# A change to a kernel

A Trainium2 kernel in Tile. Each change is traced through the code before it is run; then its result is given, and at the end why.

## The inputs

From the reference program:

~~~python
D_MODEL = 1024
BATCH = 1
SEQ = 1024
DEPTH = 1
HEAD_DIM = 64
N_ATTN_HEADS = 8
N_DELTA_HEADS = 8
ATTN_WIDTH = N_ATTN_HEADS * HEAD_DIM
DELTA_WIDTH = N_DELTA_HEADS * HEAD_DIM
MIX_WIDTH = ATTN_WIDTH + DELTA_WIDTH
DILATED_BRANCHES = ((128, 1), (512, 4), (2048, 16))
PAD_UNIT = 2048
N_BUCKETS = 32
MAX_DISTANCE = 2048
CONV_WIDTH = 4
CHUNK = 64
D_FF = (8 * D_MODEL + 3 * 256 - 1) // (3 * 256) * 256
IN_WIDTH = 3 * ATTN_WIDTH + 4 * DELTA_WIDTH + 2 * N_DELTA_HEADS
EPS = 1e-6
NEG_INF = -1e30
kernel_name = 'hybrid_dilated_attn_gated_deltanet_block'
_drawn_inputs = setup_inputs
def setup_inputs(seed: int = 0) -> dict:
    key = jax.random.key(seed)
    ks = jax.random.split(key, 20)
    f32 = jnp.float32
    def nrm(k, shape, scale):
        return jax.random.normal(k, shape, f32) * scale
    dt = jnp.exp(jax.random.uniform(ks[9], (DEPTH, N_DELTA_HEADS), f32,
                                    minval=math.log(1e-3), maxval=math.log(1e-1)))
    return {
        'x': nrm(ks[0], (BATCH, SEQ, D_MODEL), 1.0),
        'c': nrm(ks[1], (BATCH, D_MODEL), 1.0),
        'w_ada': nrm(ks[2], (DEPTH, D_MODEL, 6 * D_MODEL), 0.5 * D_MODEL ** -0.5),
        'b_ada': nrm(ks[3], (DEPTH, 6 * D_MODEL), 0.02),
        'norm_attn_g': 1.0 + nrm(ks[4], (DEPTH, D_MODEL), 0.05),
        'w_in': nrm(ks[5], (DEPTH, D_MODEL, IN_WIDTH), D_MODEL ** -0.5),
        'rel_bias': nrm(ks[6], (N_BUCKETS, N_ATTN_HEADS), 0.5),
        'conv_w': nrm(ks[7], (DEPTH, CONV_WIDTH, 3 * DELTA_WIDTH), CONV_WIDTH ** -0.5),
        'a_log': jnp.log(jax.random.uniform(ks[8], (DEPTH, N_DELTA_HEADS), f32, minval=1.0, maxval=16.0)),
        'dt_bias': dt + jnp.log(-jnp.expm1(-dt)),
        'delta_norm_g': 1.0 + nrm(ks[10], (DEPTH, HEAD_DIM), 0.05),
        'w_out': nrm(ks[11], (DEPTH, MIX_WIDTH, D_MODEL), MIX_WIDTH ** -0.5),
        'norm_ffn_g': 1.0 + nrm(ks[12], (DEPTH, D_MODEL), 0.05),
        'w_gate': nrm(ks[13], (DEPTH, D_MODEL, D_FF), D_MODEL ** -0.5),
        'w_up': nrm(ks[14], (DEPTH, D_MODEL, D_FF), D_MODEL ** -0.5),
        'w_down': nrm(ks[15], (DEPTH, D_FF, D_MODEL), D_FF ** -0.5),
        'final_norm_g': 1.0 + nrm(ks[16], (D_MODEL,), 0.05),
    }
def setup_inputs(seed=0):
    import zlib
    import numpy as np
    out = dict(_drawn_inputs(seed))
    spreads = {}
    factors = {'b_ada': 2.762,
     'norm_attn_g': 4.117,
     'rel_bias': 3.551,
     'delta_norm_g': 7.742,
     'norm_ffn_g': 4.118}
    for name, (base, spread) in spreads.items():
        noise = np.random.default_rng([zlib.crc32(name.encode()), seed]).standard_normal(out[name].shape)
        drawn = base * np.exp(spread * noise) if base else spread * noise
        out[name] = __import__('jax').numpy.asarray(drawn.astype(out[name].dtype))
    for name, factor in factors.items():
        out[name] = (out[name] * factor).astype(out[name].dtype)
    return out
~~~

## The kernel

This version passes the check below. Parts that the changes do not touch are left out, as marked.

~~~python
import math
from contextlib import ExitStack
import numpy as np
import concourse.bass as bass
import concourse.tile as tile
from concourse import mybir
from concourse.masks import make_identity
F32 = mybir.dt.float32
F32R = mybir.dt.float32r
AF = mybir.ActivationFunctionType
ALU = mybir.AluOpType
AX = mybir.AxisListType
PSUM = bass.MemoryType.PSUM
DRAM = bass.MemoryType.DRAM
P = 128
T = 1024
D = 1024
KT = D // P
TB = T // P
HALF = 512
FT = 22
SKEW = 4
TCB = 2
MODS = 2.0
EARLY = 1
EPS = 1e-6
BIG = 1e30
WSLOT = 544
def build(tc, I, out):
# ... lines 30 to 32 left out
    def pool(name, side="left", bufs=1, space=None):
        st = ExitStack()
        kw = {} if space is None else {"space": space}
        p = st.enter_context(
            tc.tile_pool(name=name, bufs=bufs, side=side, reuse_waits="tile", **kw)
        )
        return p, st
    cp = op(tc.tile_pool(name="cp", bufs=1))
    dr = op(tc.tile_pool(name="dr", bufs=1, space=DRAM))
    def const(shape, name, dt=F32):
        return cp.tile(shape, dt, name=name, tag=name)
    def urgent():
        return tc.high_priority(offset=6000)
# ... lines 46 to 60 left out
    def small(name, shape, src):
        t = const(shape, name)
        nc.sync.dma_start(t, src)
        return t
# ... lines 65 to 69 left out
    hh = [ph.tile([P, T], F32R, name=f"hh{k}", tag=f"hh{k}") for k in range(KT)]
    hl = [ph.tile([P, T], F32R, name=f"hl{k}", tag=f"hl{k}") for k in range(KT)]
    pg, spg = pool("pg", space=PSUM)
    def psb(name, tag, bufs):
        return pg.tile([P, HALF], F32, name=name, tag=tag, bufs=bufs)
    def gbank(name):
        return psb(name, "g", 2)
    def sbank(name):
        return psb(name, "s", 2)
    def tbank(name):
        return psb(name, "t", 2)
    def abank(name):
        return psb(name, "a", 1)
    def ybank(name):
        return psb(name, "y", 1)
    def start(name, tag, shape=None, dt=F32):
        n = {"xp": 2, "qk": 4, "lu": 5, "o": 2, "VN": 2, "R": 1, "tc": 2}.get(tag, 2)
        return pd.tile(shape or [P, T], dt, name=name, tag=tag, bufs=n)
    acc = start("acc", "kd")
    sqs = [start(f"sq{i}", "qd") for i in range(2)]
    ca = start("ca", "kt")
    nc.sync.dma_start(ca, I["c"].to_broadcast([P, D]))
# ... lines 92 to 98 left out
    def mod_load(i):
        was[i] = start(f"wa{i}", "qk")
        nc.sync.dma_start(was[i], I["wadaT"][i * P : (i + 1) * P])
    def mod_tile(i):
        if i not in was:
            mod_load(i)
        wa = was.pop(i)
        nc.vector.tensor_tensor_reduce(
            out=wa, in0=wa, in1=ca, scale=1.0, scalar=bada[:, i : i + 1],
            op0=ALU.mult, op1=ALU.add, accum_out=mod[:, i : i + 1],
        )
    def spread(ps, cols, name, tile_):
        n = cols.shape[1]
        parts = []
        for i in range(2):
            c = cp.tile([P, 4], F32R, name=f"sc{i}_{name}", tag=f"spc{i}", bufs=2)[:, 0:n]
# ... lines 115 to 126 left out
    def wsplit(src, n, name, eng=None, hurry=True):
        raw = wp.tile([P, slot], F32, name=f"wr_{name}", tag="wr", bufs=3)
        hi = wp.tile([P, slot], F32R, name=f"wh_{name}", tag="wh", bufs=5)
        lo = wp.tile([P, slot], F32R, name=f"wl_{name}", tag="wl", bufs=5)
        with urgent() if hurry else ExitStack():
            nc.sync.dma_start(raw[:, :n], src)
            nc.scalar.copy(hi[:, :n], raw[:, :n])
            (eng or nc.gpsimd).tensor_tensor(
                out=lo[:, :n], in0=raw[:, :n], in1=hi[:, :n].bitcast(F32), op=ALU.subtract
            )
        return hi, lo
    first = [b(f"f{j}") for j, b in enumerate([gbank] * 2 + [sbank] * 2 + [tbank] * 2 + [abank, ybank])]
    ws = {}
    def first_mm(bank, k):
        hf, j = bank // 4, bank % 4
        cs, w0 = slice(hf * HALF, (hf + 1) * HALF), slice(j * P, (j + 1) * P)
        for n_, (a, b) in enumerate(((ws[k][0], hh), (ws[k][1], hh), (ws[k][0], hl))):
            nc.tensor.matmul(
                first[bank], a[:, w0], b[k][:, cs], start=(k == 0 and n_ == 0), stop=(k == KT - 1 and n_ == 2)
            )
    wf = [start(f"wf{j}", ("dt", "xp")[j // 2], [P, 2, HALF]) for j in range(3)]
    wf = [wf[k // 2][:, k % 2] for k in range(5)]
    wf += [wp.tile([P, WSLOT], F32, name=f"wf{k}", tag="wr", bufs=3)[:, 0:HALF] for k in range(5, 8)]
    xts = [start(f"xt{k}", "lu" if k < 5 else ("vb" if k < 7 else "kd")) for k in range(KT)]
    def x_load(k):
        if k >= AHEAD:
            nc.vector.tensor_copy(xts[k][:, 0:1], G1[:, k - AHEAD : k - AHEAD + 1])
        nc.sync.dma_start(xts[k], I["xT"][k * P : (k + 1) * P])
    def w_load(k):
        nc.sync.dma_start(wf[k], I["wfirst"][k])
    AHEAD = 3
    def loads(k):
        mod_load(8 + k)
        x_load(k)
        w_load(k)
        if k > 0:
            mod_load(k - 1)
# ... lines 164 to 166 left out
    def shift(k):
        mod_tile(k)
        wr = wf[k]
        if k == 0:
            nc.vector.tensor_scalar(out=bacc, in0=wr, scalar1=mod[:, 0:1], scalar2=None, op0=ALU.mult)
        else:
            nc.vector.scalar_tensor_tensor(
                out=bacc, in0=wr, scalar=mod[:, k : k + 1], in1=bacc, op0=ALU.mult, op1=ALU.add
            )
    def square(k):
        sq = acc if k == 0 else sqs[k % 2]
        nc.scalar.activation(sq, xts[k], AF.Square)
        if k > 0:
            nc.gpsimd.tensor_tensor(out=acc, in0=acc, in1=sq, op=ALU.add)
    for k in range(KT):
        if k + 2 < KT:
# ... lines 183 to 186 left out
        hi = wp.tile([P, WSLOT], F32R, name=f"wh_f{k}", tag="wh", bufs=5)
        lo = wp.tile([P, WSLOT], F32R, name=f"wl_f{k}", tag="wl", bufs=5)
# ... lines 189 to 192 left out
        nc.vector.scalar_tensor_tensor(
            out=G1[:, k : k + 1], in0=mod[:, 8 + k : 9 + k], scalar=1.0, in1=ga[:, k : k + 1],
            op0=ALU.add, op1=ALU.mult,
        )
        for hf in range(2):
# ... lines 198 to 212 left out
    def first_end(bank):
        for k in range(KT - 3, KT):
            first_mm(bank, k)
        if bank < 2:
            for i in range(2):
                t = start(f"fr{bank}_{i}", ("o", "cs")[bank], [P, 256])
                nc.scalar.copy(t, first[bank][:, 256 * i : 256 * i + 256])
                raw.append(t)
# ... lines 221 to 231 left out
    for hf in range(2):
        if hf == 1:
            ps = gbank("rsb")
        for i in range(2):
            b = 4 * hf + 2 * i
            cs = slice(256 * i, 256 * i + 256)
            spread(ps[:, cs], r8[:, b : b + 2], f"n1_{b}", lambda n, j: start(n, ("VN", "R")[j], [P, 2, P], F32R))
            nc.scalar.copy(rs[:, b * P : b * P + 256], ps[:, cs])
    chain.__exit__(None, None, None)
# ... lines 241 to 247 left out
    R_d = dr.tile([8, 1152], F32, name="R_d")
    Rb_d = dr.tile([8, P, 1152], F32, name="Rb_d")
    for c0, c1 in ((0, 256), (256, 512), (512, 1024)):
        cs = slice(c0, c1)
        for k in range(KT):
            xt = xts[k]
            if k % 3 < 2:
# ... lines 255 to 258 left out
                nc.vector.scalar_tensor_tensor(
                    out=hl[k][:, cs], in0=xt[:, cs], scalar=mod[:, k : k + 1], in1=hh[k][:, cs].bitcast(F32),
                    op0=ALU.add, op1=ALU.subtract,
                )
            else:
# ... lines 264 to 272 left out
    for j in range(4):
# ... lines 274 to 283 left out
        nc.gpsimd.tensor_scalar(
            out=xp, in0=xp, scalar1=1.0, scalar2=fb[:, j : j + 1], op0=ALU.mult, op1=ALU.add
        )
        xps.append(xp)
# ... lines 288 to 293 left out
    class _:
        qk = dr.tile([8, P, T], F32, name="qk_d")
        va = dr.tile([TB, P, 512], F32, name="va_d")
        zg = dr.tile([2, TB, P, 256], F32, name="zg_d")
        G = dr.tile([64, P], F32, name="G_d")
        bp = dr.tile([2, 32, P], F32, name="bp_d")
        lt = dr.tile([2, P, 1024], F32, name="lt_d")
        tn = dr.tile([2, P, 1024], F32, name="tn_d")
        yd = dr.tile([6, P, T], F32, name="yd_d")
        cv = dr.tile([4, P, T], F32, name="cv_d")
        pj = dr.tile([6, P, T], F32, name="pj_d")
        R = Rb_d
        x2 = dr.tile([KT, P, T], F32, name="x2_d")
        xp = dr.tile([KT, P, T], F32, name="xp_d")
    def conv(ci, xp, dst):
        nc.scalar.activation(dst, xp, AF.Copy, scale=cw[:, ci, 3:4])
        for s_ in range(1, 4):
            nc.vector.scalar_tensor_tensor(
                out=dst[:, s_:T], in0=xp[:, 0 : T - s_], scalar=cw[:, ci, 3 - s_ : 4 - s_], in1=dst[:, s_:T],
                op0=ALU.mult, op1=ALU.add,
            )
        nc.scalar.activation(dst, dst, AF.Silu)
    kd, qd = {}, {}
    def gemm(ps, slabs, mh, ml, cs):
        n = len(slabs) * 4 * 3
        i = 0
        for (wh, wl), k0 in slabs:
            for k4 in range(4):
                w0 = slice(k4 * P, (k4 + 1) * P)
                for a, b in ((wh, mh), (wh, ml), (wl, mh)):
                    nc.tensor.matmul(ps, a[:, w0], b[k0 + k4][:, cs], start=(i == 0), stop=(i == n - 1))
                    i += 1
                yield 0.64
    def proj_d(col, name, evac):
        slabs = [(wsplit(I["wd"][col, s], 512, f"{name}_{s}"), 4 * s) for s in range(2)]
        for hf in range(2):
            ps = gbank(f"g_{name}_{hf}")
            yield from gemm(ps, slabs, hh, hl, slice(hf * HALF, (hf + 1) * HALF))
            evac(hf, ps)
    def proj_t(src, n, name, evac):
        slabs = [wsplit(src[s], 2 * n, f"{name}_{s}") for s in range(4)]
        for tb in range(TB):
            ps = gbank(f"g_{name}_{tb}")
            ts_ = slice(tb * P, (tb + 1) * P)
            i = 0
            for k in range(KT):
                wh, wl = slabs[k // 2]
                w0 = slice((k % 2) * n, (k % 2) * n + n)
                for a, b in ((hh, wh), (hl, wh), (hh, wl)):
                    nc.tensor.matmul(ps[:, :n], a[k][:, ts_], b[:, w0], start=(i == 0), stop=(i == 23))
                    i += 1
                yield 0.32
            evac(tb, ps)
    def run(gen):
        for _w in gen:
            pass
# ... lines 350 to 352 left out
    for j in range(5):
        n = min(256, 1152 - 256 * j)
        tbl = pd.tile([33, 256], F32, name=f"tbl{j}", tag="cs", bufs=2)
# ... lines 356 to 358 left out
        Rs = pd.tile([8, 256], F32, name=f"Rs{j}", tag="o", bufs=2)
# ... lines 360 to 364 left out
    def z_evac(g):
        n = 272 if g == 0 else 256
        def f(tb, ps):
            zt = pv.tile([P, 256], F32, name=f"zt{g}_{tb}", tag="zt", bufs=2)
            with urgent():
                nc.scalar.activation(zt, ps[:, 0:256], AF.Silu)
                if g == 0:
                    nc.scalar.copy(
                        ba[:, :, :, tb, :], ps[:, 256:272].rearrange("p (w g h) -> p w g h", w=2, g=2)
                    )
            nc.gpsimd.tensor_tensor(
                out=zt.rearrange("p (h d) -> p h d", h=4),
                in0=zt.rearrange("p (h d) -> p h d", h=4),
                in1=ngh.unsqueeze(1).to_broadcast([P, 4, 64]), op=ALU.mult,
            )
            nc.sync.dma_start(_.zg[g, tb], zt)
        return f
    run(proj_t(I["wz0"], 272, "z0", z_evac(0)))
    def c64(name):
        return const([P, 64], name)
# ... lines 385 to 388 left out
    def per_head(v):
        return v.rearrange("p (g h) -> p g h", g=2).unsqueeze(2).to_broadcast([P, 2, 8, 4])
    def v4(t):
        return t.rearrange("p (g n h) -> p g n h", g=2, n=8)
    nc.scalar.activation(t1, bl, AF.Tanh, scale=0.5)
    nc.vector.tensor_scalar(out=beta, in0=t1, scalar1=1.0, scalar2=0.5, op0=ALU.add, op1=ALU.mult)
    nc.scalar.activation(nalog, nalog, AF.Exp)
    for g in range(2):
        nc.vector.tensor_tensor(
            out=v4(t1)[:, g], in0=ba[:, 1, g], in1=dtb[:, 4 * g : 4 * g + 4].unsqueeze(1).to_broadcast([P, 8, 4]), op=ALU.add
        )
    nc.vector.scalar_tensor_tensor(out=t2, in0=t1, scalar=-1.0, in1=t1, op0=ALU.mult, op1=ALU.max)
    nc.scalar.activation(t2, t2, AF.Exp, scale=-1.0)
    nc.scalar.activation(t2, t2, AF.Ln, bias=ones[:, 0:1])
    nc.vector.scalar_tensor_tensor(out=t2, in0=t1, scalar=0.0, in1=t2, op0=ALU.max, op1=ALU.add)
    for g in range(2):
        nc.vector.tensor_tensor(
# ... lines 406 to 418 left out
    GT = pd.tile([64, P], F32, name="GT", tag="nbpT", bufs=1)
    nc.vector.tensor_copy(GT, ps[:64, 0:P])
    nc.sync.dma_start(_.G, GT)
    S = [[const([P, P], f"S{q}_{i}") for i in range(3)] for q in range(2)]
# ... lines 423 to 425 left out
    def bc(v, n):
        return v.unsqueeze(len(v.shape)).to_broadcast(list(v.shape) + [n])
    def delta_rows(g):
        dts = []
        for hl_ in range(4):
            dt_ = pd.tile([P, 8, P], F32, name=f"dt{g}_{hl_}", tag="lu", bufs=5)
# ... lines 432 to 444 left out
    def delta_norms(g):
        n = {}
        for name in ("rk", "eq", "nbp", "nbg", "kds", "lr"):
            n[name] = pd.tile([P, 8, 4], F32, name=f"{name}{g}", tag=name, bufs=2)
        return n
    def delta_turn(g, kind, q, src, norms=None, keep=False):
        hp = 2 * g + q
        if keep:
            ktt = pd.tile([P, 8, P], F32, name=f"kt{hp}", tag="kt", bufs=2)
        for hf in range(2):
# ... lines 455 to 460 left out
            if norms:
                sq = pd.tile([P, HALF], F32, name=f"sq{kind}{hp}_{hf}", tag="tm", bufs=1)
# ... lines 463 to 465 left out
            if norms:
                nc.vector.tensor_reduce(
                    out=norms["rk" if kind == "k" else "eq"][:, ns, 2 * q : 2 * q + 2],
                    in_=sq.rearrange("p (n e d) -> p n e d", n=4, e=2), axis=AX.X, op=ALU.add,
                )
        return ktt if keep else None
    def delta_prep(g, st, norms, kt, lts):
        rk, eq, nbp, nbg, kds, lr = (norms[k] for k in ("rk", "eq", "nbp", "nbg", "kds", "lr"))
        gs = slice(32 * g, 32 * g + 32)
        def g3(t):
            return t[:, gs].rearrange("p (n h) -> p n h", n=8)
# ... lines 477 to 484 left out
        nc.vector.tensor_scalar(
            out=eqf, in0=eqf, scalar1=EPS, scalar2=64 * EPS, op0=ALU.add, op1=ALU.mult
        )
        nc.vector.scalar_tensor_tensor(
# ... lines 489 to 494 left out
        nbpT = pd.tile([32, P], F32, name=f"nbpT{g}", tag="nbpT", bufs=1)
# ... lines 496 to 498 left out
        for hl_ in range(4):
# ... lines 500 to 503 left out
            qk = pd.tile([P, 8, P], F32, name=f"qk{g}_{hl_}", tag="qk", bufs=4)
            for dst, mov, wh in ((qk, qd[hp], "q"), (lt, kd[hp], "k")):
                for hf in range(2):
                    ps = sbank(f"kk{g}_{hl_}_{hf}_{wh}")
                    for j in range(4):
                        n = 4 * hf + j
                        nc.tensor.matmul(
                            ps[:, j * P : (j + 1) * P], kd[hp][rows, n * P : (n + 1) * P],
                            mov[rows, n * P : (n + 1) * P], start=True, stop=True,
                        )
# ... lines 514 to 527 left out
        for q in range(2):
# ... lines 529 to 534 left out
            eb = pd.tile([P, 8, P], F32, name=f"eb{hp}", tag="dt", bufs=2)
# ... lines 536 to 544 left out
            nc.gpsimd.tensor_tensor(
                out=qd[hp], in0=qd[hp], in1=eb.rearrange("p n i -> p (n i)"), op=ALU.mult
            )
        st.update(nbp=nbp, nbg=nbg, eq=eq, kt=kt, lts=lts, qks=qks, gs=gs)
    def delta_v(g, st, vps):
        st["vb"] = []
        for q in range(2):
            hp = 2 * g + q
            vd = pd.tile([P, T], F32, name=f"vd{hp}", tag="lu", bufs=5)
            conv(8 + hp, vps[q](), vd)
            vb = pd.tile([P, 8, P], F32, name=f"vb{hp}", tag="vb", bufs=2)
            bh = beta[:, st["gs"]].rearrange("p (n h) -> p n h", n=8)[:, :, 2 * q : 2 * q + 2]
            for hf in range(2):
                ps = sbank(f"trv{hp}_{hf}")
                for j in range(4):
                    nc.tensor.transpose(
                        ps[:, j * P : (j + 1) * P], vd[:, (4 * hf + j) * P : (4 * hf + j + 1) * P], ident
                    )
                nc.vector.tensor_tensor(
                    out=vb[:, 4 * hf : 4 * hf + 4].rearrange("p n (e d) -> p n e d", e=2),
                    in0=ps.rearrange("p (n e d) -> p n e d", n=4, e=2),
                    in1=bc(bh[:, 4 * hf : 4 * hf + 4], 64), op=ALU.mult,
                )
            st["vb"].append(vb)
    def delta_inverse(g, st):
        nt = pd.tile([P, 32, 32], F32, name=f"nt{g}", tag="dt", bufs=2)
        nc.sync.dma_start(nt.rearrange("p j i -> p (j i)"), _.lt[g])
        bpr = pd.tile([P, 32], F32, name=f"bpr{g}", tag="nbpT", bufs=1)
# ... lines 573 to 578 left out
        tt = pd.tile([P, 32, 32], F32, name=f"tt{g}", tag="dt", bufs=2)
# ... lines 580 to 582 left out
        for j in range(31):
            m = 31 - j
            tmp = pd.tile([P, 256], F32, name=f"tm{g}_{j}", tag="tm", bufs=1)
# ... lines 586 to 590 left out
            nc.vector.tensor_tensor(
                out=tt[:, j + 1 : 32, 0 : j + 1], in0=tt[:, j + 1 : 32, 0 : j + 1], in1=tv, op=ALU.add
            )
        nc.sync.dma_start(_.tn[g], ttf)
        tn = pd.tile([P, 32, 32], F32, name=f"tn{g}", tag="dt", bufs=2)
# ... lines 596 to 600 left out
        def head(hl_):
# ... lines 602 to 604 left out
            U = pd.tile([P, 8, P], F32, name=f"U{g}_{hl_}", tag="lu", bufs=5)
            st["U"].append(U)
            tc_ = pd.tile([P, 8, 64], F32, name=f"tc_{g}_{hl_}", tag="tc", bufs=TCB)
            t64, c2 = tc_[0:64], tc_[64:128]
            cs = pd.tile([P, 8, 32], F32, name=f"cs{g}_{hl_}", tag="cs", bufs=2)
# ... lines 610 to 619 left out
                bs = slice(32 * b, 32 * b + 32)
                nc.vector.transpose(U[bs, :, bs], tnh[bs])
            nc.scalar.copy(t64[0:32, :, 0:32], tnh[0:32])
            nc.scalar.copy(t64[32:64, :, 32:64], tnh[32:64])
            yield
            for b in (0, 2):
                up = slice(32 * b + 32, 32 * b + 64)
                nc.vector.tensor_tensor(out=cs[up], in0=pv[up, 0], in1=bc(nb[up], 32), op=ALU.mult)
            yield
            for n in range(8):
                nc.tensor.matmul(pv[32:64, 1, n, :], U[32:64, n, 32:64], cs[32:64, n, :], start=True, stop=True)
                for b in (0, 2):
                    lo = slice(32 * b, 32 * b + 32)
                    up = slice(32 * b + 32, 32 * b + 64)
                    nc.tensor.matmul(pv[lo, 1, n, :], cs[up, n, :], U[up, n, up], start=True, stop=True)
            yield
            nc.scalar.copy(t64[32:64, :, 0:32], pv[32:64, 1])
            nc.scalar.copy(U[0:32, :, 32:64], pv[0:32, 1])
            nc.scalar.copy(U[64:96, :, 96:128], pv[64:96, 1])
            yield
            ps = sbank(f"lw{g}_{hl_}")
            pw = ps.rearrange("p (n c) -> p n c", n=8)
            for n in range(8):
                nc.tensor.matmul(pw[64:128, n, :], lt[0:64, n, 64:128], t64[:, n, :], start=True, stop=True)
            yield
            nc.vector.tensor_tensor(out=c2, in0=pw[64:128], in1=bc(nb[64:128], 64), op=ALU.mult)
            yield
            ps = tbank(f"lx{g}_{hl_}")
            px_ = ps.rearrange("p (n c) -> p n c", n=8)
            for n in range(8):
                nc.tensor.matmul(px_[0:64, n, :], c2[:, n, :], U[64:128, n, 64:128], start=True, stop=True)
            yield
            nc.scalar.copy(U[0:64, :, 64:128], px_[0:64])
        heads = []
        for step in range(3 * SKEW + 8):
            if step % SKEW == 0 and step // SKEW < 4:
                heads.append(head(step // SKEW))
            for h in heads:
                next(h, None)
    def delta_scan(g, st):
        def state(n):
            r0 = 32 * g + 4 * n
            tk = slice(n * P, (n + 1) * P)
            So = [S[q][n % 3] for q in range(2)]
            Sn = [S[q][(n + 1) % 3] for q in range(2)]
            VN = pd.tile([P, 4, 64], F32, name=f"VN{g}_{n}", tag="VN", bufs=2)
            R = pd.tile([P, 4, 64], F32, name=f"R{g}_{n}", tag="R", bufs=1) if n > 0 else None
            bank = [tbank(f"st{g}_{n}_{q}") for q in range(2)]
            for q in range(2):
                if n > 0:
                    nc.tensor.matmul(bank[q][:, 0:P], kd[2 * g + q][:, tk], So[q], start=True, stop=True)
            for q in range(2):
                for e in range(2):
                    h = 2 * q + e
                    if n > 0:
                        nc.vector.scalar_tensor_tensor(
                            out=R[:, h, :], in0=bank[q][:, 64 * e : 64 * e + 64], scalar=st["nbg"][:, n, h : h + 1],
                            in1=st["vb"][q][:, n, 64 * e : 64 * e + 64], op0=ALU.mult, op1=ALU.add,
                        )
            for q in range(2):
                for e in range(2):
                    h = 2 * q + e
                    rhs = R[:, h, :] if n > 0 else st["vb"][q][:, n, 64 * e : 64 * e + 64]
                    nc.tensor.matmul(
                        bank[q][:, P + 64 * e : P + 64 * e + 64], st["U"][h][:, n, :], rhs, start=True, stop=True
                    )
            for q in range(2):
                nc.scalar.copy(VN[:, 2 * q : 2 * q + 2, :].rearrange("p h d -> p (h d)"), bank[q][:, P : 2 * P])
            if n < 7:
                for q in range(2):
                    nc.tensor.matmul(
                        bank[q][:, 2 * P : 3 * P], st["kt"][q][:, n, :],
                        VN[:, 2 * q : 2 * q + 2, :].rearrange("p h d -> p (h d)"), start=True, stop=True,
                    )
                for q in range(2):
                    for e in range(2):
                        bl_ = slice(64 * e, 64 * e + 64)
                        pv = bank[q][bl_, 2 * P + 64 * e : 2 * P + 64 * e + 64]
                        if n == 0:
                            nc.vector.tensor_copy(Sn[q][bl_, bl_], pv)
                        else:
                            nc.vector.scalar_tensor_tensor(
                                out=Sn[q][bl_, bl_], in0=So[q][bl_, bl_],
                                scalar=eGl[bl_, r0 + 2 * q + e : r0 + 2 * q + e + 1], in1=pv, op0=ALU.mult, op1=ALU.add,
                            )
            kept[n] = VN, So
        def readout(n, VN, So):
            tk = slice(n * P, (n + 1) * P)
            ps = (ybank if g == 0 else sbank)(f"o{g}_{n}")
            for q in range(2):
                if n > 0:
                    nc.tensor.matmul(
                        ps[:, q * P : (q + 1) * P], qd[2 * g + q][:, tk], So[q], start=True, stop=False,
                        skip_group_check=True,
                    )
                for e in range(2):
                    h = 2 * q + e
                    nc.tensor.matmul(
                        ps[:, 64 * h : 64 * h + 64], st["qks"][h][:, n, :], VN[:, h, :], start=(n == 0),
                        stop=True, skip_group_check=True,
                    )
            o = pd.tile([P, 4, 64], F32, name=f"o{g}_{n}", tag="o", bufs=2)
            nc.scalar.copy(o.rearrange("p h d -> p (h d)"), ps[:, 0:256])
            zt = pd.tile([P, 256], F32, name=f"zl{g}_{n}", tag="zl", bufs=1)
            nc.sync.dma_start(zt, _.zg[g, n])
            sq = pd.tile([P, 4, 64], F32, name=f"os{g}_{n}", tag="os", bufs=1)
            nc.gpsimd.tensor_tensor(out=sq, in0=o, in1=o, op=ALU.mult)
            f = pd.tile([P, 4], F32, name=f"of{g}_{n}", tag="of", bufs=2)
            nc.vector.tensor_reduce(out=f, in_=sq, axis=AX.X, op=ALU.add)
            nc.vector.scalar_tensor_tensor(
                out=f, in0=f, scalar=1.0 / 64, in1=st["eq"][:, n, :], op0=ALU.mult, op1=ALU.add
            )
            nc.gpsimd.tensor_tensor(out=f, in0=f, in1=mhalf[:, 0:4], op=ALU.pow)
            nc.vector.tensor_tensor(out=o, in0=o, in1=bc(f, 64), op=ALU.mult)
            nc.vector.tensor_tensor(
                out=o.rearrange("p h d -> p (h d)"), in0=o.rearrange("p h d -> p (h d)"), in1=zt, op=ALU.mult
            )
            return o
        def turn(n, o):
            tk = slice(n * P, (n + 1) * P)
            ps = (abank if g == 0 else sbank)(f"yt{g}_{n}")
            for q in range(2):
                nc.tensor.transpose(
                    ps[:, q * P : (q + 1) * P], o[:, 2 * q : 2 * q + 2, :].rearrange("p h d -> p (h d)"), ident
                )
            yt = pd.tile([P, 2, P], F32, name=f"yt{g}_{n}", tag="yt", bufs=1)
            nc.scalar.copy(yt.rearrange("p q t -> p (q t)"), ps[:, 0:256])
            nc.sync.dma_start(_.yd[2 * g : 2 * g + 2, :, tk].rearrange("q p t -> p q t"), yt)
        kept, outs = {}, {}
        for n in range(8 + 3):
            if n < 8:
                state(n)
            if 1 <= n <= 8:
                outs[n - 1] = readout(n - 1, *kept.pop(n - 1))
            if n >= 3:
                turn(n - 3, outs.pop(n - 3))
    QA, KA, QD, KD, VD = 0, 4, 8, 12, 16
    def va_evac(c):
        def f(tb, ps):
            t = pv.tile([P, 256], F32, name=f"va{c}_{tb}", tag="vt", bufs=2)
            with urgent():
                nc.scalar.copy(t, ps[:, 0:256])
            nc.sync.dma_start(_.va[tb, :, 256 * c : 256 * c + 256], t)
        return f
    def to_xp(xp):
        def f(hf, ps):
            with urgent():
                nc.scalar.copy(xp[:, hf * HALF : (hf + 1) * HALF], ps)
        return f
    def spill(name, dst):
        def f(hf, ps):
            for i in range(2):
                t = pv.tile([P, 256], F32, name=f"sp_{name}_{hf}_{i}", tag="vt", bufs=2)
                with urgent():
                    nc.scalar.copy(t, ps[:, 256 * i : 256 * i + 256])
                nc.sync.dma_start(dst[:, HALF * hf + 256 * i : HALF * hf + 256 * i + 256], t)
        return f
    mq = const([P, 32, 4], "mq")
    def modulation():
        for q in range(4):
            cs = slice(256 * q, 256 * q + 256)
            ca = pv.tile([P, 256], F32, name=f"ca{q}", tag="mc", bufs=1)
            nc.sync.dma_start(ca, I["c"][:, cs].to_broadcast([P, 256]))
            nc.scalar.activation(ca, ca, AF.Silu)
            for i in range(16, 48):
                wa = pv.tile([P, 256], F32, name=f"wb{i}_{q}", tag="zt", bufs=2)
                nc.sync.dma_start(wa, I["wadaT"][i * P : (i + 1) * P, cs])
                nc.vector.tensor_tensor_reduce(
                    out=wa, in0=wa, in1=ca, scale=1.0, scalar=bada[:, i : i + 1] if q == 0 else mq[:, i - 16, q - 1 : q],
                    op0=ALU.mult, op1=ALU.add, accum_out=mq[:, i - 16, q : q + 1],
                )
                yield
        nc.vector.tensor_copy(mod[:, 16:48], mq[:, :, 3])
        nc.vector.scalar_tensor_tensor(
            out=G2, in0=mod[:, 32:40], scalar=1.0, in1=gff, op0=ALU.add, op1=ALU.mult
        )
    done = set()
    mods = modulation()
    def others():
        xps = []
        for q in range(2):
            xp = pd.tile([P, T], F32, name=f"xp_v{q}", tag="xp", bufs=2)
            yield from proj_d(VD + q, f"vd{q}", to_xp(xp))
            vxp[q] = xp
        def group1(which):
            for i, (kind, col) in enumerate((("kd", KD), ("qd", QD), ("vd", VD))):
                if kind in which:
                    for q in range(2):
                        yield from proj_d(col + 2 + q, f"{kind}{2 + q}", spill(f"{kind}{q}", _.pj[2 * i + q]))
                    done.add(kind)
        yield from group1(("kd", "qd"))
        yield from proj_t(I["wz1"], 256, "z1", z_evac(1))
        for c in range(2):
            yield from proj_t(I["wva"][c], 256, f"va{c}", va_evac(c))
        yield from group1(("vd",))
        for hp in range(4):
            for col, kk in ((KA, 4), (QA, 0)):
                yield from proj_d(col + hp, f"a{kk}_{hp}", spill(f"a{kk}_{hp}", _.qk[kk + hp]))
            done.add(hp)
    def mixed():
        t = 0.0
        for c in others():
            yield c
            t += c
            if t > MODS and "vd" in done:
                t -= MODS
                next(mods, None)
        run(mods)
    vxp = {}
    fill = mixed()
    def until(ready):
        while not ready():
            next(fill)
    def fetch(i, name):
        xp = pd.tile([P, T], F32, name=f"xp_{name}", tag="xp", bufs=2)
        nc.sync.dma_start(xp, _.pj[i])
        return xp
    def delta_early():
        for j in range(4):
            kind, q = ("k", j) if j < 2 else ("q", j - 2)
            t = pd.tile([P, T], F32, name=f"cv{j}", tag="dt", bufs=2)
            conv((4 if kind == "k" else 0) + 2 + q, fetch(j, f"{kind}{2 + q}"), t)
            delta_turn(1, kind, q, t, norms=norms[1])
            nc.sync.dma_start(_.cv[j], t)
    norms = [delta_norms(g) for g in range(2)]
    def delta(g):
        st = {}
        kt = []
        for j in range(4):
            kind, q = ("k", j) if j < 2 else ("q", j - 2)
            hp = 2 * g + q
            t = pd.tile([P, T], F32, name=f"{kind}d{hp}", tag=f"{kind}d", bufs=2)
            (kd if kind == "k" else qd)[hp] = t
            if g == 0:
                conv((4 if kind == "k" else 0) + hp, xps[j], t)
                kt.append(delta_turn(g, kind, q, t, norms=norms[0], keep=kind == "k"))
            else:
                nc.sync.dma_start(t, _.cv[j])
                if kind == "k":
                    kt.append(delta_turn(g, kind, q, t, keep=True))
        delta_prep(g, st, norms[g], kt[0:2], delta_rows(g))
        if g == 0:
            until(lambda: 1 in vxp)
        else:
            until(lambda: "vd" in done)
        delta_v(g, st, [lambda q=q: vxp[q] if g == 0 else fetch(4 + q, f"v{2 + q}") for q in range(2)])
        delta_inverse(g, st)
        if g == 0:
            until(lambda: "qd" in done)
        delta_scan(g, st)
        if g == 0:
            delta_early()
    delta(0)
    delta(1)
    until(lambda: EARLY - 1 in done)
    run(mods)
    sd.close()
    pa, sa = pool("pa")
    turns = [0]
    def scores(name):
        turns[0] += 1
        return abank(name) if turns[0] % 3 == 0 else sbank(name)
    yh, yl = {}, {}
    def att_load(hp):
        va = pa.tile([P, TB, P], F32, name=f"va{hp}", tag="va", bufs=2)
        nc.sync.dma_start(va, _.va[:, :, P * hp : P * hp + P].rearrange("b p d -> p b d"))
        hs = []
        for e in range(2):
            h = 2 * hp + e
            raws = []
            for kk in (0, 4):
                r = pa.tile([P, T], F32, name=f"raw{kk}_{h}", tag="raw", bufs=2)
                for i in range(2):
                    nc.sync.dma_start(r[64 * i : 64 * i + 64], _.qk[kk + hp, 64 * e : 64 * e + 64, :])
                raws.append(r)
            QS = pa.tile([P, T], F32R, name=f"QS{h}", tag="QS", bufs=3)
            KS = pa.tile([P, T], F32R, name=f"KS{h}", tag="KS", bufs=3)
            if e == 0:
                KL = pa.tile([P, T], F32R, name=f"KL{hp}", tag="KL", bufs=2)
            top, low = slice(64 * e, 64 * e + 64), slice(64 - 64 * e, 128 - 64 * e)
            nc.scalar.mul(QS, raws[0], -0.125)
            nc.vector.scalar_tensor_tensor(
                out=QS[low], in0=raws[0][low], scalar=-0.125, in1=QS[low].bitcast(F32),
                op0=ALU.mult, op1=ALU.subtract,
            )
            nc.scalar.copy(KS, raws[1])
            nc.gpsimd.tensor_tensor(out=KL[top], in0=raws[1][top], in1=KS[top].bitcast(F32), op=ALU.subtract)
            ng = pa.tile([P, T], F32, name=f"ng{h}", tag="ng", bufs=2)
            nc.sync.dma_start(
                ng,
                bass.AP(tensor=_.R.tensor, offset=_.R[h, 0:1, :].offset + 127, ap=[[1151, P], [1, T]]),
            )
            hs.append((QS, KS, KL, ng))
        return va, hs
    loaded = {}
    ybanks = {}
    def att_score(hp, qb, e):
        h = 2 * hp + e
        nk = (qb + 1) * P
        qs = slice(qb * P, qb * P + P)
        QS, KS, KL, ng = loaded[hp][1][e]
        X = pa.tile([P, T], F32, name=f"X{h}_{qb}", tag="X", bufs=3)
        sc = pa.tile([P, 4], F32, name=f"sc{h}_{qb}", tag="sc", bufs=6)
        m = None
        for c0 in range(0, nk, HALF):
            c1 = min(nk, c0 + HALF)
            ps = scores(f"S{h}_{qb}_{c0}")
            nc.tensor.matmul(ps[:, 0 : c1 - c0], QS[:, qs], KS[:, c0:c1], start=True, stop=False)
            nc.tensor.matmul(
                ps[:, 0 : c1 - c0], QS[64 * e : 64 * e + 64, qs], KL[64 * e : 64 * e + 64, c0:c1],
                start=False, stop=True,
            )
            i = c0 // HALF
            u = P * (7 - qb)
            nc.vector.tensor_tensor_reduce(
                out=X[:, c0:c1], in0=ps[:, 0 : c1 - c0], in1=ng[:, u + c0 : u + c1], scale=1.0,
                scalar=(3e38 if m is None else m), op0=ALU.add, op1=ALU.min, accum_out=sc[:, i : i + 1],
            )
            m = sc[:, i : i + 1]
        nc.scalar.activation(X[:, 0:nk], X[:, 0:nk], AF.Exp, scale=-1.0, bias=m, accum_out=sc[:, 2:3])
        nc.vector.reciprocal(sc[:, 3:4], sc[:, 2:3])
        nc.gpsimd.tensor_scalar(
            out=X[:, 0:nk], in0=X[:, 0:nk], scalar1=sc[:, 3:4], scalar2=0.0, op0=ALU.mult, op1=ALU.add
        )
        return X
    def att_turn(hp, qb, e, X):
        h = 2 * hp + e
        et = pa.tile([P, TB, P], F32, name=f"et{h}_{qb}", tag="et", bufs=4)
        for c0 in range(0, qb + 1, 4):
            c1 = min(qb + 1, c0 + 4)
            ps = tbank(f"tr{h}_{qb}_{c0}")
            for kb in range(c0, c1):
                nc.tensor.transpose(ps[:, (kb - c0) * P : (kb - c0 + 1) * P], X[:, kb * P : kb * P + P], ident)
            eo = et[:, c0:c1].rearrange("p b q -> p (b q)")
            if c0 > 0:
                nc.vector.tensor_copy(eo, ps[:, 0 : (c1 - c0) * P])
            else:
                nc.scalar.copy(eo, ps[:, 0 : (c1 - c0) * P])
        return et
    def att_value(hp, qb, ets):
        va = loaded[hp][0]
        if qb % 4 == 0:
            ybanks[hp] = ybank(f"y{hp}_{qb}")
        yps = ybanks[hp]
        yc = slice((qb % 4) * P, (qb % 4 + 1) * P)
        for kb in range(qb + 1):
            for e in range(2):
                nc.tensor.matmul(
                    yps[64 * e : 64 * e + 64, yc], va[:, kb, 64 * e : 64 * e + 64], ets[e][:, kb, :],
                    start=(kb == 0), stop=(kb == qb),
                )
        if qb % 4 == 3:
            cs = slice((qb - 3) * P, (qb + 1) * P)
            if hp < EARLY:
                t = pa.tile([P, HALF], F32, name=f"yo{hp}_{qb}", tag="xo", bufs=3)
                nc.scalar.copy(t, yps)
                nc.sync.dma_start(_.yd[4 + hp, :, cs], t)
                return
            nc.scalar.copy(yh[hp][:, cs], yps)
            nc.vector.tensor_tensor(out=yl[hp][:, cs], in0=yps, in1=yh[hp][:, cs].bitcast(F32), op=ALU.subtract)
    def attend(hps):
        units = [(hp, qb) for hp in hps for qb in range(TB)]
        xs, ets = {}, {}
        for i in range(len(units) + 2):
            if i < len(units):
                hp, qb = units[i]
                if hp not in loaded:
                    loaded[hp] = att_load(hp)
                if qb == 2 and hp < 3 and hp + 1 in done:
                    loaded[hp + 1] = att_load(hp + 1)
                xs[i] = []
                for e in range(2):
                    xs[i].append(att_score(hp, qb, e))
            if 1 <= i <= len(units):
                hp, qb = units[i - 1]
                ets[i - 1] = []
                for e in range(2):
                    ets[i - 1].append(att_turn(hp, qb, e, xs[i - 1][e]))
                del xs[i - 1]
            if i >= 2:
                hp, qb = units[i - 2]
                att_value(hp, qb, ets.pop(i - 2))
    def out_delta():
        for d in range(KT):
            slabs = [(wsplit(I["wo"][d, 1], 512, f"wo{d}_1"), 4)]
            for hf in range(2):
                cs = slice(hf * HALF, (hf + 1) * HALF)
                xo = pa.tile([P, HALF], F32, name=f"xo{d}_{hf}", tag="xo", bufs=3)
                nc.sync.dma_start(xo, I["xT"][d * P : (d + 1) * P, cs])
                ps = gbank(f"wo{d}_1_{hf}")
                yield from gemm(ps, slabs, yh, yl, cs)
                with urgent():
                    nc.vector.scalar_tensor_tensor(
                        out=xo, in0=ps, scalar=mod[:, 16 + d : 17 + d], in1=xo, op0=ALU.mult, op1=ALU.add,
                    )
                nc.sync.dma_start(_.xp[d, :, cs], xo)
    attend(range(EARLY))
    run(fill)
    sh_.close()
    py, sy = pool("py", side="right")
    for k in range(KT):
        yh[k] = py.tile([P, T], F32R, name=f"yh{k}", tag=f"yh{k}")
        yl[k] = py.tile([P, T], F32R, name=f"yl{k}", tag=f"yl{k}")
    def y_load(k, i):
        for hf in range(2):
            cs = slice(hf * HALF, (hf + 1) * HALF)
            r = pa.tile([P, HALF], F32, name=f"ydr{k}_{hf}", tag="xo", bufs=3)
            nc.sync.dma_start(r, _.yd[i, :, cs])
            nc.scalar.copy(yh[k][:, cs], r)
            nc.vector.tensor_tensor(out=yl[k][:, cs], in0=r, in1=yh[k][:, cs].bitcast(F32), op=ALU.subtract)
    for k in range(4, 8):
        y_load(k, k - 4)
    attend(range(EARLY, 4))
    for k in range(EARLY):
        y_load(k, 4 + k)
    run(out_delta())
    sa.close()
    pf, sf = pool("pf")
    px, sx = pool("px")
    h2h = [pf.tile([P, T], F32R, name=f"h2h{k}", tag=f"h2h{k}") for k in range(KT)]
    h2l = [pf.tile([P, T], F32R, name=f"h2l{k}", tag=f"h2l{k}") for k in range(KT)]
    for hf in range(2):
        cs = slice(hf * HALF, (hf + 1) * HALF)
        acc = pf.tile([P, HALF], F32, name=f"acc2_{hf}", tag="acc2", bufs=1)
        x2 = []
        for d in range(KT):
            slabs = [(wsplit(I["wo"][d, 0], 512, f"wo{d}_0_{hf}"), 0)]
            t = px.tile([P, HALF], F32, name=f"x2_{d}_{hf}", tag="x2", bufs=12)
            nc.sync.dma_start(t, _.xp[d, :, cs])
            ps = gbank(f"wo{d}_0_{hf}")
            run(gemm(ps, slabs, yh, yl, cs))
            with urgent():
                nc.vector.scalar_tensor_tensor(
                    out=t, in0=ps, scalar=mod[:, 16 + d : 17 + d], in1=t, op0=ALU.mult, op1=ALU.add,
                )
            x2.append(t)
            if d == 0:
                nc.scalar.activation(acc, t, AF.Square)
            else:
                sq = pf.tile([P, HALF], F32, name=f"sq2_{hf}_{d}", tag="sq2", bufs=2)
                nc.scalar.activation(sq, t, AF.Square)
                nc.gpsimd.tensor_tensor(out=acc, in0=acc, in1=sq, op=ALU.add)
            nc.sync.dma_start(_.x2[d, :, cs], t)
        ps = tbank(f"ssq2_{hf}")
        nc.tensor.matmul(ps, ones, acc, start=True, stop=True)
        rs = pf.tile([P, HALF], F32, name=f"rs2_{hf}", tag="rs2", bufs=1)
        nc.scalar.activation(rs, ps, AF.Sqrt, bias=eps1, scale=1.0 / D)
        nc.vector.reciprocal(rs, rs)
        for d in range(KT):
# ... lines 1069 to 1073 left out
            nc.vector.scalar_tensor_tensor(
                out=h2l[d][:, cs], in0=t, scalar=mod[:, 24 + d : 25 + d], in1=h2h[d][:, cs].bitcast(F32),
                op0=ALU.add, op1=ALU.subtract,
            )
    sx.close()
# ... lines 1079 to 1082 left out
    act = [pc.tile([P, T], F32, name=f"act{f}", tag=f"act{f}") for f in range(FT)]
    def fbank(name):
        return pq.tile([P, HALF], F32, name=name, tag="f", bufs=8)
# ... lines 1086 to 1102 left out
    def down(hf, s):
        cs = slice(hf * HALF, (hf + 1) * HALF)
        dps = [fbank(f"dp{hf}_{4 * s + j}") for j in range(4)]
        for f in range(FT):
            ah = pz.tile([P, HALF], F32R, name=f"ah{hf}_{s}_{f}", tag="ah", bufs=4)
            al_ = pz.tile([P, HALF], F32R, name=f"al{hf}_{s}_{f}", tag="al", bufs=4)
# ... lines 1109 to 1112 left out
            for j in range(4):
                w0 = slice(j * P, (j + 1) * P)
                for n_, (a, b) in enumerate(((wh, ah), (wh, al_), (wl, ah))):
                    nc.tensor.matmul(
                        dps[j], a[:, w0], b, start=(f == 0 and n_ == 0), stop=(f == FT - 1 and n_ == 2)
                    )
        xr = []
        for j in range(4):
            d = 4 * s + j
            t = pz.tile([P, HALF], F32, name=f"xr{hf}_{d}", tag="xr", bufs=12)
            nc.sync.dma_start(t, _.x2[d, :, cs])
            with urgent():
                nc.vector.scalar_tensor_tensor(
                    out=t, in0=dps[j], scalar=mod[:, 40 + d : 41 + d], in1=t, op0=ALU.mult, op1=ALU.add
                )
            sq = pz.tile([P, HALF], F32, name=f"sq3_{hf}_{d}", tag="sq3", bufs=3)
# ... lines 1129 to 1131 left out
            else:
                a = pz.tile([P, HALF], F32, name=f"acc3_{hf}_{d}", tag="acc3", bufs=3)
                nc.gpsimd.tensor_tensor(out=a, in0=accs[hf], in1=sq, op=ALU.add)
                accs[hf] = a
            xr.append(t)
        return xr
    def final(hf, xr):
# ... lines 1139 to 1142 left out
        r4 = pz.tile([P, 4], F32, name=f"r4_{hf}", tag="r4", bufs=2)
        nc.scalar.activation(r4, ps[:, 0:4], AF.Sqrt, bias=eps1, scale=1.0 / D)
        nc.vector.reciprocal(r4, r4)
        dg = pz.tile([P, 4, P], F32, name=f"dg3_{hf}", tag="dg3", bufs=1)
# ... lines 1147 to 1169 left out
def _bucket_table():
    d = 1023 - np.arange(1152)
    dist_f = np.maximum(d, 1).astype(np.float32)
    large = 16 + (np.log(dist_f / np.float32(16)) / np.float32(math.log(128)) * np.float32(16)).astype(np.int32)
    bucket = np.where(d < 16, d, np.minimum(large, 31))
    count = sum(((d >= 0) & (d % r == 0) & (d <= w)).astype(int) for w, r in ((128, 1), (512, 4), (2048, 16)))
    t = np.zeros((33, 1152), np.float32)
    ok = count > 0
    t[bucket[ok], np.nonzero(ok)[0]] = 1.0
    t[32] = np.where(ok, np.log(np.maximum(count, 1)), -BIG).astype(np.float32)
    return t
def _layout(x, c, w_ada, b_ada, norm_attn_g, w_in, rel_bias, conv_w, a_log, dt_bias,
            delta_norm_g, w_out, norm_ffn_g, w_gate, w_up, w_down, final_norm_g):
    A = {k: np.asarray(v) for k, v in locals().items() if k not in ("A",)}
    ct = np.ascontiguousarray
    def halves(w):
        n = w.shape[1] // P
        return ct(w.reshape(2, 4, P, n, P).transpose(3, 0, 2, 1, 4).reshape(n, 2, P, 512))
    def quarters(w):
        n = w.shape[1]
        return ct(w.reshape(4, 2, P, n).transpose(0, 2, 1, 3).reshape(4, P, 2 * n))
    def cols(v):
        return ct(v.reshape(-1, P).T)
    w = A["w_in"][0]
    qa, ka, va, qd, kd, vd, z, b, a = np.split(w, np.cumsum([512] * 7 + [8]), axis=1)
    first = np.concatenate([kd[:, :256], qd[:, :256]], axis=1)
    return {
        "xT": ct(A["x"][0].T),
# ... lines 1198 to 1207 left out
        "wfirst": ct(first.reshape(KT, P, 512)),
        "wd": halves(np.concatenate([qa, ka, qd, kd, vd], axis=1)),
        "wz0": quarters(np.concatenate([z[:, :256], b, a], axis=1)),
        "wz1": quarters(z[:, 256:]),
        "wva": np.stack([quarters(va[:, :256]), quarters(va[:, 256:])]),
        "rel": ct(A["rel_bias"]),
        "tbl": _bucket_table(),
# ... lines 1215 to 1219 left out
def kernel(**inputs):
    import concourse.bacc as _bacc
    from concourse.bass_utils import run_bass_kernel_spmd as _run
    nc = _bacc.Bacc("TRN2", target_bir_lowering=False, num_devices=1)
    arrays, aps = {}, {}
    for name, a in _layout(**inputs).items():
        arrays[f"in_{name}"] = a
        aps[name] = nc.dram_tensor(f"in_{name}", a.shape, mybir.dt.from_np(a.dtype), kind="ExternalInput").ap()
    out = nc.dram_tensor("out_xT", (D, T), F32, kind="ExternalOutput").ap()
# ... lines 1229 to 1233 left out
~~~

## The check

Each version is built for the chip and then run in the instruction-level simulator with its race detector on. The run must end, and the outputs must be finite and agree with the reference within bounds. A version can fail by a data race, a semaphore race, a deadlock, NaN or inf, wrong values, a read of memory that it has not written, or a refusal by the build. The simulator fills memory that was never written with NaN and refuses most reads of bytes that still belong to an earlier tile. Tile gives a tile its slot at its first write; tiles of one tag take their slots in the order in which the code first writes them, while other ready work may be reordered; a deadlock over slots is found when the kernel is built. The race detector takes semaphore waits and drains, with what follows from them, as order. Queue order serves between TensorE's matmuls and transposes, except in the row-tile case below; on another engine it does not order a compute instruction's write after an earlier compute instruction's read, whatever the distance. It also counts as data races, when nothing orders them, two engines on one PSUM bank and 32-partition quadrant, reads included; two matmuls from different row tiles of one tiling mode into one bank and quadrant; and two Pool instructions in which different Q7 cores both read or both write the same 16 partitions, the cores being counted from each operand's start partition. A wait on an engine's compute instruction covers its earlier compute instructions. Most reads of SBUF or PSUM bytes last written under another tensor's name are refused, padding included.

## Change 1, to the kernel above

~~~diff
--- before.py
+++ after.py
@@ -807,11 +807,11 @@
                     for q in range(2):
                         yield from proj_d(col + 2 + q, f"{kind}{2 + q}", spill(f"{kind}{q}", _.pj[2 * i + q]))
                     done.add(kind)
-        yield from group1(("kd", "qd"))
+        yield from group1(("kd", "qd", "vd"))
         yield from proj_t(I["wz1"], 256, "z1", z_evac(1))
         for c in range(2):
             yield from proj_t(I["wva"][c], 256, f"va{c}", va_evac(c))
-        yield from group1(("vd",))
+        done.add("va")
         for hp in range(4):
             for col, kk in ((KA, 4), (QA, 0)):
                 yield from proj_d(col + hp, f"a{kk}_{hp}", spill(f"a{kk}_{hp}", _.qk[kk + hp]))
@@ -821,7 +821,7 @@
         for c in others():
             yield c
             t += c
-            if t > MODS and "vd" in done:
+            if t > MODS and "va" in done:
                 t -= MODS
                 next(mods, None)
         run(mods)
~~~

### Trace

1. The diff by hunk.
- Hunk 1a: `group1(("kd", "qd"))` becomes `group1(("kd", "qd", "vd"))`. The two `vd` projections (`gbank`, tags `wr`/`wh`/`wl`, tag `vt`, DRAM `_.pj[4]` and `_.pj[5]`) move ahead of `proj_t(I["wz1"], ...)` and of both `wva` projections.
- Hunk 1b: the later `group1(("vd",))` is replaced by `done.add("va")`.
- Hunk 2: the gate on stepping `mods` changes from `"vd" in done` to `"va" in done`. This affects tags `mc` and `zt`, and `mq`.

2. Hunk 1a, indices. In `group1` the enumeration gives i=0 for kd, 1 for qd and 2 for vd, before any filter by `which`. The spills therefore go to `_.pj[0..1]`, `_.pj[2..3]` and `_.pj[4..5]`, as before. `vd` columns are VD+2 = 18 and 19, also as before. Does `fetch(4 + q, ...)` still follow its writer? `until(lambda: "vd" in done)` precedes `delta_v` for g=1, and `done.add("vd")` follows both spills. That line closes it.

3. Hunk 1a, where the generator halts. `fill` is advanced in printed lines only by `until` and by `run(fill)`.
- `delta(0)` runs `until(lambda: 1 in vxp)`, which stops inside kd for q=0.
- It next runs `until(lambda: "qd" in done)`. The resumption that adds "qd" runs on into `proj_d` of vd2, up to its first `yield 0.64`.
- `delta_scan(0)` reads `_.zg[0, n]`, written by `run(proj_t(I["wz0"], 272, "z0", z_evac(0)))` long before. Closed for g=0.
- `delta_early` fetches `_.pj[0..3]`, all written by then.

4. `delta(1)`. `until(lambda: "vd" in done)` advances through vd2 and vd3. The resumption that adds "vd" enters `proj_t(I["wz1"], 256, "z1", z_evac(1))`: four `wsplit` calls, `gbank("g_z1_0")`, three matmuls for k=0, then `yield 0.32`. `evac(tb, ps)` is reached only after k=7, so no `z_evac(1)` call has been traced.

5. Who writes `_.zg[1]` before `delta_scan(1)` reads it? After the `until`, the calls are `delta_v`, `delta_inverse` and `delta_scan(1, st)`. `delta_v` and `delta_scan` are fully printed and contain no `next(fill)`; `delta_inverse` has left-out lines, and its printed step loop advances only `heads`. In `readout(0, ...)` the line `nc.sync.dma_start(zt, _.zg[g, n])` with g=1, n=0 reads `_.zg[1, 0]`. The middle trip reads `_.zg[1, 4]`, and the last `_.zg[1, 7]`. The only writer is `nc.sync.dma_start(_.zg[g, tb], zt)` in `z_evac(1)`, traced from `until(lambda: EARLY - 1 in done)`, after `delta(1)`.

6. Could Tile put the write ahead of the read? Dependencies are recorded in traced order: the read comes first, so the later write becomes a write after read and is held behind it. The g=0 writes of `zg_d` touch other bytes, and the read does not wait for a write traced after it. The 8 x 128 x 256 fp32 half of index 1 is thus read with nothing written in it.

7. The consequence. `zt` receives the never-written bytes, and `out=o..., in1=zt, op=ALU.mult` carries them to `turn`, `_.yd[2:4]` and the output. In the old order, "vd" was added only after z1 and both `va` groups, so that wait covered `_.zg[1]` too; the move removes that cover.

8. Slots at the halt. z1 holds four `wh`/`wl` buffers of five and one `g` bank of two while `delta(1)` is traced. Does `delta(1)` use them? It takes `sbank`, `tbank` and `pd` tags, plus `fetch` on `xp` with two buffers; none is `g`, `wr`, `wh` or `wl`. No cycle arises there.

9. Hunks 1b and 2. Is "va" added before `mods` must finish? `done.add("va")` precedes the KA/QA loop, and `until(lambda: EARLY - 1 in done)` passes it. `run(mods)` then drains the rest before `sd.close()`, and before `mod[:, 16:48]` is used in `out_delta`. `_.va` is written before hp=0 enters `done`, so `att_load` is covered. The `zt` tag, shared by `z_evac` and `modulation`, now has all z1 tiles ahead of every modulation tile, as before.

10. Forecast. One fault was found, and it is met on every schedule: `delta_scan(1)` loads `_.zg[1, n]` before any write to it. It should appear as a read of never-written memory; the NaN fill travelling to the output is the same fault seen later. No race or slot cycle was found ahead of it.

Verdict before the run: it reads memory that it has not written, or goes out of bounds (chance of passing: 3 in 100).

### Result

The version produced NaN or inf.

~~~text
NonfiniteError: zg_d_682 has 32768 nan elements, 100%
~~~

## Trying a fix

Step 5 found this: `zg_d_682` is `_.zg`, and 32768 is 128 x 256, one `_.zg[1, n]` block, 100% NaN. A repair must trace all of z1 before `delta_scan(1)`; waiting there leaves the early `vd` and the "va" gate intact.

~~~diff
--- before.py
+++ after.py
@@ -810,4 +810,5 @@
         yield from group1(("kd", "qd", "vd"))
         yield from proj_t(I["wz1"], 256, "z1", z_evac(1))
+        done.add("z1")
         for c in range(2):
             yield from proj_t(I["wva"][c], 256, f"va{c}", va_evac(c))
@@ -865,6 +866,5 @@
         delta_v(g, st, [lambda q=q: vxp[q] if g == 0 else fetch(4 + q, f"v{2 + q}") for q in range(2)])
         delta_inverse(g, st)
-        if g == 0:
-            until(lambda: "qd" in done)
+        until(lambda: ("qd" if g == 0 else "z1") in done)
         delta_scan(g, st)
         if g == 0:
~~~

All eight writes of `_.zg[1]` are now traced before the first read, so each read waits for its write. The new halt lies in the first `wva` projection, holding four of five `wh` and `wl` buffers and one `g` bank, none of which `delta_scan(1)` takes. `_.va` and the modulation are still finished before their uses. The small remaining risk is a hazard in the changed schedule or in left-out lines. Chance of passing: 91 in 100.

The patched version passed the check.

The run confirms the new wait before `delta_scan(1)`; the patched version was not run on a chip. It cures the fault and keeps all of the change. "must trace all of z1 before `delta_scan(1)`" is too strong: each `_.zg[1, n]` write need only precede its own `readout`. Waiting for "z1" at `until(lambda: "vd" in done)` would also serve, but the patch leaves `delta_v` and `delta_inverse` traced ahead of z1's remainder.

## Why change 1 failed

Tile takes dependencies in traced order, as the code and the check's NaN fill of unwritten memory bear out: a read traced before the only writer does not wait for it, and the writer waits behind the read. Before the change, `until(lambda: "vd" in done)` also covered z1. A chip would be harmed too (not run): the emitted program loads whatever DRAM held and multiplies it into the output.

The trace in hindsight. Steps 4 and 5 decided it, and both hold. Step 10 expected the fault to "appear as a read of never-written memory", with NaN seen later. The result shows it as a NaN report on the DRAM tile itself: same event, same cause.

Step 5 leaned on left-out lines of `delta_inverse`; the result fits its assumption that they do not advance `fill`. The patched version keeps the moved `vd` and the "va" gate, and during `delta_scan(1)` it halts at the first yield of the first `wva` projection with the slot counts of step 8, so the doubts in steps 8 and 9 close as traced.

To carry over. When a change moves work inside a generator that is advanced until a flag is set, list every buffer that the old position of the flag also covered, and check that each later reader still follows its writer in traced order.
